# A change to a kernel

A Trainium2 kernel in raw Bass. Each change is traced through the code before it is run; then its result is given, and at the end why.

## The inputs

From the reference program:

~~~python
D_MODEL = 2048
BATCH = 1
SEQ = 256
DEPTH = 2
DEC_BATCH = 8
DEC_SEQ = 4
PAST_LEN = 2048
PAGE_SIZE = 128
EXPAND = 2
D_INNER = EXPAND * D_MODEL
N_AB = (DEPTH + 1) // 2
N_C = DEPTH // 2
CHUNK = 64
EPS = 1e-6
GLA_WIDTH = D_INNER // 2
GLA_HEADS = 4
GLA_DK = GLA_WIDTH // 2 // GLA_HEADS
GLA_DV = GLA_WIDTH // GLA_HEADS
GLA_QK = GLA_HEADS * GLA_DK
GLA_LOWRANK = 16
GLA_GATE_TEMP = 16.0
ML_WIDTH = D_INNER // 2
ML_HEADS = 4
ML_DK = ML_WIDTH // 2 // ML_HEADS
ML_DV = ML_WIDTH // ML_HEADS
ML_QK = ML_HEADS * ML_DK
ML_CONV = 4
AB_SPLITS = (GLA_QK, GLA_QK, GLA_WIDTH, GLA_WIDTH, GLA_LOWRANK,
             ML_QK, ML_QK, ML_WIDTH, ML_WIDTH, ML_WIDTH, ML_HEADS, ML_HEADS)
AB_IN = 2 * GLA_QK + 2 * GLA_WIDTH + GLA_LOWRANK + 2 * ML_QK + 3 * ML_WIDTH + 2 * ML_HEADS
SSD_HEAD_DIM = 64
SSD_HEADS = D_INNER // SSD_HEAD_DIM
SSD_GROUPS = 8
SSD_HPG = SSD_HEADS // SSD_GROUPS
SSD_STATE = 128
SSD_CONV = 4
SSD_CONV_DIM = D_INNER + 2 * SSD_GROUPS * SSD_STATE
~~~

The reference program's inputs, by name, type and shape:

~~~text
x_prompt: float32 [1, 256, 2048]
x_sample: float32 [8, 4, 2048]
state_gla: float32 [1, 8, 4, 256, 512]
state_mlstm_c: float32 [1, 8, 4, 256, 512]
state_mlstm_n: float32 [1, 8, 4, 256]
state_mlstm_m: float32 [1, 8, 4]
state_mlstm_conv: float32 [1, 8, 3, 2048]
state_ssm: float32 [1, 8, 64, 64, 128]
state_ssm_conv: float32 [1, 8, 3, 6144]
norm_ab: float32 [1, 2048]
w_in_ab: float32 [1, 2048, 14360]
gla_w_a2: float32 [1, 16, 1024]
gla_b_a: float32 [1, 1024]
gla_norm: float32 [1, 2048]
mlstm_conv_w: float32 [1, 4, 2048]
mlstm_conv_b: float32 [1, 2048]
mlstm_b_i: float32 [1, 4]
mlstm_b_f: float32 [1, 4]
mlstm_norm: float32 [1, 2048]
w_out_ab: float32 [1, 4096, 2048]
norm_c: float32 [1, 2048]
w_in_c: float32 [1, 2048, 10304]
ssd_conv_w: float32 [1, 4, 6144]
ssd_conv_b: float32 [1, 6144]
ssd_dt_bias: float32 [1, 64]
ssd_a_log: float32 [1, 64]
ssd_d: float32 [1, 64]
ssd_norm: float32 [1, 4096]
w_out_c: float32 [1, 4096, 2048]
final_norm: float32 [2048]
~~~

## The kernel

This version passes the check below. Parts that the changes do not touch are left out, as marked.

~~~python
from contextlib import ExitStack
import concourse.bass as bass
import numpy as np
from concourse import mybir
from concourse.alu_op_type import AluOpType as ALU
F32 = mybir.dt.float32
F32R = mybir.dt.float32r
U32 = mybir.dt.uint32
ACT = mybir.ActivationFunctionType
P = 128
D = 2048
TP, NB, TD = 256, 8, 4
TS = NB * TD
T = TP + TS
S0 = TP
KT = D // P
# ... lines 17 to 26 left out
C_NAB, C_NC, C_FN, C_GN, C_MN, C_BA, C_MCB = 0, 16, 32, 48, 64, 80, 88
# ... lines 28 to 31 left out
class Steps:
    def __init__(self, eng, sem):
        self.eng, self.sem, self.n = eng, sem, 0
    def then_wait(self, ins):
        ins.then_inc(self.sem, 1)
        self.n += 1
        self.eng.wait_ge(self.sem, self.n)
    def restart(self):
        self.eng.sem_clear(self.sem)
        self.n = 0
class Core:
    def __init__(self, nc, ctx):
        self.nc, self.ctx = nc, ctx
        sb, ps = self.sb, self.ps
        self.xn_hi = sb("xn_hi", [P, KT, T], F32R)
        self.xn_lo = sb("xn_lo", [P, KT, T], F32R)
# ... lines 48 to 50 left out
        self.ident = sb("ident", [P, P])
# ... lines 52 to 54 left out
        self.seg = sb("seg", [P, NB])
        self.fold = sb("fold", [P, TS])
        self.keep = sb("keep", [P, T])
        self.parT = sb("parT", [P, 640])
        self.bank = [ps(f"bank{i}", [P, 512]) for i in range(8)]
# ... lines 60 to 66 left out
def load_unit(sp, core, ws, quad, j, src):
    sp.wait_ge(ws["split"], quad * UNITS + (j + 1))
    sp.sem_inc(ws["turns"], 1)
# ... lines 70 to 74 left out
def split_lo_unit(dve, core, ws, quad, j):
    dve.wait_ge(ws["hi"], quad * UNITS + (j + 1))
    dve.tensor_tensor(core.w_lo[:, j], core.w_raw[:, j % RAW], core.w_hi[:, j].bitcast(F32),
                      ALU.subtract).then_inc(ws["split"], 1)
def project_unit(pe, core, ws, quad, j, hi, lo, kt0, banks, first, last):
    pe.wait_ge(ws["split"], quad * UNITS + (j + 1 + RAW))
    for m in range(2):
        for kk in range(UK):
# ... lines 83 to 85 left out
            e = last and j == UNITS - 1 and kk == UK - 1
# ... lines 87 to 96 left out
def rsqrt_act(act, out, var, steps):
    steps.then_wait(act.activation(out, var, ACT.Ln))
    return act.activation(out, out, ACT.Exp, scale=-0.5)
def rsqrt_newton(dve, r, var, tmp, steps):
    steps.then_wait(dve.tensor_tensor(tmp, r, r, ALU.mult))
    steps.then_wait(dve.scalar_tensor_tensor(tmp, tmp, -0.5, var, ALU.mult, ALU.mult))
    return dve.scalar_tensor_tensor(r, tmp, 1.5, r, ALU.add, ALU.mult)
def samples(ap, width=TD):
    return ap.rearrange("p (b t) -> p b t", t=width)
def samples2(ap, width=TD):
    return ap.rearrange("p k (b t) -> p k b t", t=width)
class NormJob:
    def __init__(self, core, sem, tag, xT, wcol, sq, var, r, tmp, y=None):
        self.core, self.xT, self.wcol, self.y = core, xT, wcol, y
# ... lines 111 to 116 stand in the diff
        sp.dma_start(dst[:, 4 * q:4 * q + 4], self.xT[:, 4 * q:4 * q + 4]).then_inc(self.stored[q], 16)
    def scalar_square(self, act, k, wait):
        if k >= 4:
            act.wait_ge(self.sq_free, k - 3)
        act.wait_ge(self.ready, wait)
        act.activation(self.sq[:, k % 4], self.xT[:, k], ACT.Square).then_inc(self.squared, 1)
    def vector_sum(self, dve, k, slot):
        dve.wait_ge(self.squared, k + 1)
        if isinstance(k, int) and k == 0:
            dve.tensor_copy(self.tmp[:], self.sq[:, slot]).then_inc(self.sq_free, 1)
        else:
            dve.wait_ge(self.sq_free, k)
            dve.tensor_tensor(self.tmp[:], self.tmp[:], self.sq[:, slot], ALU.add).then_inc(self.sq_free, 1)
    def tensor_total(self, pe, bank):
        pe.wait_ge(self.sq_free, KT)
        pe.matmul(bank[:, 0:T], self.core.ones[:], self.tmp[:], start=True, stop=True).then_inc(self.total, 1)
    def scalar_r(self, act, steps, then=None):
        act.wait_ge(self.var_ok, 1)
        rsqrt_act(act, self.r[:], self.var[:], steps).then_inc(self.r0, 1)
        if then is not None:
# ... lines 137 to 164 stand in the diff
        dve.tensor_tensor(c.xn_lo[:, k:k + 4], self.xT[:, k:k + 4], c.xn_hi[:, k:k + 4].bitcast(F32), ALU.subtract
                          ).then_inc(self.done, 1)
def gate_product(pe, core, hi, lo, out, normed, done):
    for k in range(KT):
        if k % 4 == 0:
            pe.wait_ge(normed, k // 4 + 1)
        pe.matmul(out, hi[:, k], core.xn_hi[:, k], start=k == 0, stop=False)
        pe.matmul(out, hi[:, k], core.xn_lo[:, k], start=False, stop=False)
        ins = pe.matmul(out, lo[:, k], core.xn_hi[:, k], start=False, stop=k == KT - 1)
    ins.then_inc(done, 1)
def gate_weights(core, ctx):
    return [core.sb("gate_" + n, [P, KT, 96], d, ctx) for n, d in (("w", F32), ("w_hi", F32R), ("w_lo", F32R))]
def setup(nc, core, io, scr, ws, gw):
    with ExitStack() as tmp:
        sb = lambda n, s, d=F32: core.sb(n, s, d, tmp)
        sem = lambda n: nc.alloc_semaphore(name="su_" + n)
        xr = sb("x_rows", [P, 3, D])
        xT = sb("su_xT", [P, KT, T])
        par = sb("par_rows", [P, 5, P])
        dsk = sb("d_skip", [32, 2])
        segw = sb("seg_wide", [P, 4, NB])
        sq, var, r, t1 = sb("su_sq", [P, 4, T]), sb("su_var", [P, T]), sb("su_r", [P, T]), sb("su_t", [P, T])
        x_in = [sem(f"x_in{q}") for q in range(4)]
        p_in, p_in_pool, made, dve_s, act_s, dex, tr, par_t = (
            sem(n) for n in ("par_in", "par_in_pool", "masks", "dve", "act", "d_wide", "x_turned", "par_turned"))
        ppar, msteps, gw_in, gw_hi, gw_lo, prod = (sem(n) for n in "par_pe pool gate_w_in gate_w_hi gate_w_lo product".split())
        norm = NormJob(core, sem, "norm", xT, C_NAB, sq, var, r, t1)
        block = tmp.enter_context(nc.Block())
        rows = lambda ap: ap.rearrange("o (t c) -> (o t) c", c=P)
        plan = [(rows(io["norm_ab"]), 0, 0), (rows(io["norm_c"]), 0, 16),
# ... lines 195 to 201 left out
        def _(sp):
# ... lines 203 to 210 left out
            for q in range(KT // 4):
                norm.store(sp, scr["x0T"], q)
        @block.gpsimd
        def _(pool):
            pool.memset(gw[0][:], 0.0).then_inc(msteps, 1)
            pool.memset(core.ident[:], 0.0)
            pool.memset(core.tri[:], 1.0)
            pool.memset(core.smask[:], 1.0)
            pool.memset(segw[:], 1.0).then_inc(msteps, 1)
            pool.wait_ge(msteps, 2)
            pool.affine_select(out=core.ident[:], in_=core.ident[:], compare_op=ALU.not_equal, fill=1.0,
                               base=0, pattern=[[-1, P]], channel_multiplier=1)
            pool.affine_select(out=core.tri[:], in_=core.tri[:], compare_op=ALU.is_ge, fill=0.0,
                               base=0, pattern=[[1, P]], channel_multiplier=-1)
            sm, sg = samples(core.smask[:]), segw[:]
            pool.affine_select(out=sm, in_=sm, compare_op=ALU.is_ge, fill=0.0, base=96,
                               pattern=[[TD, NB], [1, TD]], channel_multiplier=-1)
            pool.affine_select(out=sg, in_=sg, compare_op=ALU.is_ge, fill=0.0, base=0,
                               pattern=[[-TS, 4], [-TD, NB]], channel_multiplier=1).then_inc(msteps, 1)
            pool.wait_ge(msteps, 3)
            pool.affine_select(out=sm, in_=sm, compare_op=ALU.is_ge, fill=0.0, base=-96,
                               pattern=[[-TD, NB], [0, TD]], channel_multiplier=1)
            pool.affine_select(out=sg, in_=sg, compare_op=ALU.is_ge, fill=0.0, base=TD - 1,
                               pattern=[[TS, 4], [TD, NB]], channel_multiplier=-1).then_inc(made, 1)
            for src, slot, row in plan[6:]:
                pool.dma_start(par[row:row + src.shape[0], slot], src).then_inc(p_in_pool, 16)
# ... lines 237 to 242 stand in the diff
            dve.memset(core.ones[:], 1.0)
            st.then_wait(dve.memset(core.keep[:], 1.0))
            dve.memset(core.keep[:, 0:1], 0.0)
            dve.memset(samples(core.keep[:, S0:T])[:, :, 0:1], 0.0)
            for k in range(KT):
                dve.wait_ge(tr, k + 1)
                dve.tensor_copy(xT[:, k], core.bank[k % 4][:, 0:T]).then_inc(norm.ready, 1)
                if k >= 2:
# ... lines 251 to 275 stand in the diff
        @block.scalar
        def _(act):
            st = Steps(act, act_s)
            for src, slot, row in plan[:6]:
                act.dma_start(par[row:row + src.shape[0], slot], src).then_inc(p_in, 16)
            act.dma_start(dsk[:], io["ssd_d"].rearrange("o (t two) -> (o t) two", two=2)).then_inc(p_in, 16)
            for k in range(KT):
                norm.scalar_square(act, k, k + 1)
            act.wait_ge(gw_in, 48)
            act.activation(gw[1][:], gw[0][:], ACT.Copy).then_inc(gw_hi, 1)
            act.sem_inc(ws["used"], UNITS)
            norm.scalar_r(act, st, lambda: split_hi(act, core, ws, 0))
        @block.tensor
        def _(pe):
            pe.wait_ge(made, 1)
            for k in range(KT):
                if k % 4 == 0:
                    pe.wait_ge(x_in[k // 4], 48)
                if k >= 4:
                    pe.wait_ge(norm.ready, k - 3)
                c = slice(k * P, (k + 1) * P)
                b = core.bank[k % 4]
                pe.transpose(b[:, 0:P], xr[:, 0, c], core.ident[:])
                pe.transpose(b[:, P:2 * P], xr[:, 1, c], core.ident[:])
                pe.transpose(b[:, S0:T], xr[0:TS, 2, c], core.ident[0:TS, 0:TS]).then_inc(tr, 1)
            norm.tensor_total(pe, core.bank[4])
            pe.wait_ge(dex, 1)
            for s, n in ((0, 104), (1, 128), (2, 96), (3, 96), (4, 48)):
                if s >= 2:
                    pe.wait_ge(par_t, s - 1)
                pe.transpose(core.bank[6 + s % 2][:, (s // 2) * P:(s // 2) * P + n], par[0:n, s],
                             core.ident[0:n, 0:n]).then_inc(ppar, 1)
            pe.wait_ge(gw_lo, 1)
            gate_product(pe, core, gw[1], gw[2], core.bank[7][0:96, 0:T], norm.done, prod)
# ... lines 310 to 315 left out
class Gates0:
    def __init__(self, core, sem, io, out, scr, g, ctx, skip, gap):
        self.core, self.io, self.out, self.scr, self.g = core, io, out, scr, g
# ... lines 319 to 323 left out
        self.bif, self.m0, self.dex = sb("ml_bias", [4, 8]), sb("ml_m0", [4, NB]), sb("dec_exp", [4, NB])
# ... lines 325 to 328 left out
        (self.s_in, self.n_in, self.ag_d, self.gps, self.u_d, self.sp_d, self.fu_d, self.fl_d, self.rows_d, self.dx_d, self.tps,
         self.gc_d, self.saved, self.done) = (sem("g0_" + n) for n in (
             "small_in n_in ag gate_psum u softplus f_u f_softplus rows decay turned gcum saved done").split())
# ... lines 332 to 339 left out
    def gpsimd(self, pool):
        out, scr, m = self.out, self.scr, self.m
        pool.wait_ge(self.rows_d, 1)
        pool.dma_start(scr["ml_rows"], self.R[:]).then_inc(self.saved, 16)
        pool.dma_start(out["mm_p"][0].rearrange("b h -> h b"), m[:, TP - 1:TP]).then_inc(self.saved, 16)
        pool.dma_start(out["mm_s"][0].rearrange("b h -> h b"),
                       samples(m[:, S0:T])[:, :, TD - 1]).then_inc(self.saved, 16)
        pool.wait_ge(self.gc_d, 8)
        pool.dma_start(scr["gcum"], self.au[:]).then_inc(self.saved, 16)
        pool.wait_ge(self.saved, 64)
    def scalar(self, act, at, st):
        if at == (0, 0):
            act.wait_ge(self.fu_d, 1)
            st.then_wait(act.activation(self.fa[:], self.fr[:], ACT.Abs))
            st.then_wait(act.activation(self.fa[:], self.fa[:], ACT.Exp, scale=-1.0))
# ... lines 355 to 358 left out
        if at == (1, 0):
            st.then_wait(act.activation(self.au[:], self.au[:], ACT.Exp, scale=-1.0))
            act.wait_ge(self.rows_d, 1)
            act.activation(self.dex[:], self.R[:, R_DEC:R_N], ACT.Exp).then_inc(self.dx_d, 1)
        if at == (1, 1):
            act.activation(self.au[:], self.au[:], ACT.Ln, bias=1.0).then_inc(self.sp_d, 1)
    def tensor(self, pe, at):
        core, B = self.core, self.core.bank
# ... lines 367 to 374 left out
        if at == (0, 3):
            pe.wait_ge(self.n_in, 32)
            pe.wait_ge(self.u_d, 8)
            for t in range(16):
                pe.transpose(B[5][:, 24 * t:24 * t + 24], self.crow[:, t * P:(t + 1) * P], core.ident[0:24, 0:24])
            for t in range(8):
                i = pe.transpose(B[6][:, NB * t:NB * t + NB], self.g["nrow"][:, t * P:(t + 1) * P], core.ident[0:NB, 0:NB])
            i.then_inc(self.tps, 1)
        if at == (1, 3):
            pe.wait_ge(self.dx_d, 1)
            for j in range(3):
                pe.transpose(B[7][:, 4 * j:4 * j + 4], self.apad[:, j * P:(j + 1) * P], core.ident[0:4, 0:4])
            pe.transpose(B[7][0:NB, 16:20], self.dex[:], core.ident[0:4, 0:4]).then_inc(self.tps, 1)
    def vector(self, dve, at, st):
        core, g, B = self.core, self.g, self.core.bank
        ir, fr, fa, fc, a, am, M, m, big = (self.ir, self.fr, self.fa, self.fc, self.a, self.am, self.M, self.m, self.big)
        m0, R, apad, mn, au = self.m0, self.R, self.apad, self.mn, self.au
        if at is None:
            st.then_wait(dve.tensor_scalar(big[:], core.keep[0:4, :], 1.0, 3.0e38, ALU.subtract, ALU.mult))
# ... lines 394 to 398 left out
            dve.tensor_scalar(fr[:], fr[:], self.bif[:, 1:2], None, ALU.add).then_inc(self.fu_d, 1)
# ... lines 400 to 404 left out
        if at == (0, 2):
            dve.wait_ge(self.fu_d, 1)
            dve.wait_ge(self.fl_d, 1)
            st.then_wait(dve.scalar_tensor_tensor(fr[:], fr[:], 0.0, fa[:], ALU.min, ALU.subtract))
            st.then_wait(dve.tensor_tensor_scan(fc[:], core.keep[0:4, :], fr[:], 0.0, ALU.mult, ALU.add))
            dve.memset(apad[:, TP:384], 0.0)
            st.then_wait(dve.tensor_tensor(a[:], ir[:], fc[:], ALU.subtract))
# ... lines 412 to 416 left out
        if at == (0, 3):
            st.then_wait(dve.tensor_tensor_scan(M[:], big[:], am[:], 0.0, ALU.add, ALU.max))
            st.then_wait(dve.tensor_tensor(m[:], fc[:], M[:], ALU.add))
            Ms = samples(M[:, S0:T])
            last = Ms[:, :, TD - 1:TD].broadcast_to([4, NB, TD])
# ... lines 422 to 426 left out
            dve.tensor_tensor(R[:, R_DEC:R_N], m0[:], Ms[:, :, TD - 1], ALU.subtract).then_inc(self.rows_d, 1)
        if at == (1, 3):
            dve.wait_ge(self.sp_d, 1)
            st.then_wait(dve.scalar_tensor_tensor(mn[:], mn[:], 0.0, au[:], ALU.min, ALU.subtract))
        if at in ((2, 0), (2, 1)):
            for t in ((0, 1, 2, 3), (4, 5, 6, 7))[at[1]]:
                dve.tensor_tensor_scan(au[:, t], core.keep[:], mn[:, t], 0.0, ALU.mult, ALU.add).then_inc(self.gc_d, 1)
        if at == (2, 2):
# ... lines 435 to 439 left out
            dve.sem_inc(self.done, 1)
G_QI, G_QR, G_QE, G_KI, G_KF, G_N = 0, T, T + 192, T + 224, T + 608, 2 * T + 608
UPD = 16
def ab_mixers(nc, core, io, out, scr, g, ws):
    with ExitStack() as tmp:
        sb = lambda n, s, d=F32: core.sb(n, s, d, tmp)
        sem = lambda n: nc.alloc_semaphore(name="ab_" + n)
# ... lines 447 to 464 left out
        CP = 3 + TP + NB * 7
        CL = CP - 3
        oT, wide = sb("oT", [P, 4, T]), sb("wide", [P, 2, 4, CP])
# ... lines 468 to 486 left out
        gw = sb("out_dt_w", [P, KT, 64])
        cqf = cq[:].rearrange("p m c -> p (m c)")
        op.place([cqf[:, c:c + 2 * T].rearrange("p (m t) -> p m t", t=T) for c in (0, 2 * T)] + [Ek[:], kf[:]], *bufs[:2])
        rest = OutRest(nc, core, sem, io, out, scr, op, gw, *bufs[2:], None)
# ... lines 491 to 546 left out
        def pool_wait(pool, sm, value):
            pool.wait_ge(sm, value)
            pool.sem_inc(s["pool_w"], 1)
# ... lines 550 to 594 left out
        def _(pool):
            g0.gpsimd(pool)
            load_gates(pool, 0)
            pool_wait(pool, g0.done, 1)
# ... lines 599 to 682 left out
        def t_pv(pe, ml, h, H):
# ... lines 684 to 688 left out
            for f in range(4):
# ... lines 690 to 693 left out
                mm(bk[:, S0:T], state_rows(ml)[:, c], core.fold[:], start=False, stop=True).then_inc(s["o_psum"], 1)
# ... lines 695 to 787 left out
        def a_e0(act, part, h, st):
            if part == "gla":
                act.wait_ge(s["gates_taken"], h + 1)
                st.then_wait(act.activation(Ek[:], DD[:, :, 0:T], ACT.Exp, scale=-1.0 / 16))
                act.activation(DD[:], DD[:], ACT.Exp, scale=1.0 / 16).then_inc(s["e_exp"], 1)
# ... lines 793 to 801 left out
        def a_part(act, slot, ml, h, H, st):
            if slot == 0:
# ... lines 804 to 809 left out
                if ml:
                    act.wait_ge(s["o_ready"], H)
                    act.activation(sq, act_b[:, 4:8], ACT.Tanh, scale=0.5).then_inc(s["tanh_o"], 1)
                if not (isinstance(H, int) and H == 0):
                    act.wait_ge(s["o_ready"], H)
                act.activation(tz, act_b[:, 8:12], ACT.Tanh, scale=0.5).then_inc(s["tanh_z"], 1)
# ... lines 816 to 852 left out
        def _(act):
            st = Steps(act, s["act"])
            act.sem_inc(s["proj_free"], 2)
# ... lines 856 to 901 left out
        def v_gla_factors(dve, h, st):
# ... lines 903 to 905 left out
            prod = lambda c0, n, x: dve.tensor_tensor(DD[:, :, c0:c0 + n], DD[:, :, c0:c0 + n], x, ALU.mult)
# ... lines 907 to 917 left out
        def v_stacks(dve, ml, h, H, st):
            for stack, x, order in ((ks4, kf[:, :, S0:T], (0, 0, 1)), (vs4, act_b[:, (0 if ml else 4):(4 if ml else 8), S0:T], (0, 1, 0))):
# ... lines 920 to 925 left out
                st.then_wait(dve.tensor_tensor(r4[:, :, TS * i:TS * i + TS], x, stack[:, :, 0:TS], ALU.subtract))
# ... lines 927 to 973 left out
        def v_ml_factors(dve, h, st):
# ... lines 975 to 978 left out
            st.then_wait(dve.tensor_tensor(qe[:], qv[:, :, S0:T], mlb[:, R_M0:R_DEC].unsqueeze(1).broadcast_to([P, 2, TS]), ALU.mult))
# ... lines 980 to 991 left out
        def v_part(dve, slot, ml, h, H, st):
            if slot == 0:
# ... lines 994 to 1012 left out
                st.then_wait(dve.tensor_scalar(wn[:], core.parT[:, bass.ds(h * 4 + c0, 4)], 0.5, None, ALU.mult))
            if slot == 1:
# ... lines 1015 to 1018 left out
                dve.tensor_tensor(k3m[:], B[6][0:96, 0:DK].unsqueeze(1).broadcast_to([96, NB, DK]),
                                  core.seg[0:96].unsqueeze(2).broadcast_to([96, NB, DK]), ALU.mult).then_inc(s["k_rows"], 1)
                if ml:
# ... lines 1022 to 1025 left out
                    dve.sem_inc(s["ml_rows_used"], 1)
            if slot == 2 and ml:
# ... lines 1028 to 1033 left out
                dve.scalar_tensor_tensor(oT[:], sq, 1.0, oT[:], ALU.add, ALU.mult).then_inc(s["k_rest"], 1)
            if slot == 3:
                dve.wait_ge(s["o_sq"], H + 1)
                st.then_wait(dve.tensor_tensor(sq[:, 0:2], sq[:, 0:2], sq[:, 2:4], ALU.add))
                dve.tensor_tensor(sq[:, 0], sq[:, 0], sq[:, 1], ALU.add).then_inc(s["sq_sum"], 1)
                dve.wait_ge(s["rms"], H + 1)
                dve.tensor_scalar(var[:], B[6][:, 0:T], 1.0 / DV, EPS, ALU.mult, ALU.add).then_inc(s["var_ok"], 1)
                dve.wait_ge(s["tanh_z"], H + 1)
                dve.scalar_tensor_tensor(tz, tz, 1.0, act_b[:, 8:12], ALU.add, ALU.mult)
                if ml:
# ... lines 1044 to 1047 left out
                    dve.scalar_tensor_tensor(nout, g["nrow"][:, bass.ds(h * DK, DK)], g["dcol"][:, bass.ds(h, 1)],
                                             B[7][0:NB, DK:2 * DK], ALU.mult, ALU.add).then_inc(s["n_done"], 1)
# ... lines 1050 to 1055 left out
        def v_update(dve, H, i0, i1):
            for i in range(i0, i1):
                b, kt = i // 2, i % 2
                dve.wait_ge(s["upd"], H * UPD + (i + 1))
                dve.scalar_tensor_tensor(state[:, b, kt], state[:, b, kt], dec[:, kt, b:b + 1], B[4 + i % 4][:, :],
                                         ALU.mult, ALU.add).then_inc(s["upd_done"], 1)
# ... lines 1062 to 1078 left out
        def _(dve):
            st = Steps(dve, s["dve"])
            dve.sem_inc(s["upd_done"], 4)
            dve.memset(att[:], 0.0)
            st.then_wait(dve.memset(cq[:, :, 0:3], 0.0))
            for ml, h, q0, sml, sh, H in turns(dve):
# ... lines 1085 to 1124 left out
                if ml is not None:
                    dve.sem_inc(s["qk_used"], 1)
                    dve.sem_inc(s["e0"], 1)
                if ml:
                    dve.wait_ge(s["upd_done"], h * UPD + (4 * UPD + 4))
                    st.then_wait(dve.tensor_copy(dec[:], mlb[:, R_DEC:R_N].unsqueeze(1).broadcast_to([P, 2, NB])))
# ... lines 1131 to 1134 left out
class OutProj:
    def __init__(self, core, sem, io, scr, ws, last, par0):
        self.core, self.ws, self.last, self.par0 = core, ws, last, par0
        self.q0 = Q_OUT_C if last else Q_OUT_AB
        self.w = io["w_out_c" if last else "w_out_ab"][0].rearrange("(k p) c -> p k c", p=P)
        self.scr, self.x_src = scr, scr["x1T" if last else "x0T"]
# ... lines 1141 to 1145 left out
        self.pairs = [(core.bank[0], core.bank[1]), (core.bank[2], core.bank[3])]
    def place(self, slots, o2_hi, o2_lo):
        self.slots, self.o2_hi, self.o2_lo = slots, o2_hi, o2_lo
    def load_weights(self, sp, n, j):
        half, og = (n // OG, n % OG) if isinstance(n, int) else (1, n - OG)
        k = KT * half + UK * j
# ... lines 1152 to 1162 left out
    def low_o(self, dve, c):
        hi, lo = self.chunk(c)
        dve.wait_ge(self.o_high, c + 1)
        dve.tensor_tensor(lo, lo.bitcast(F32), hi.bitcast(F32), ALU.subtract).then_inc(self.o_split, 1)
# ... lines 1167 to 1173 left out
    def project(self, pe, n, j):
# ... lines 1175 to 1178 left out
        par = (n + self.par0) % 2 if isinstance(n, int) else None
        project_unit(pe, c, self.ws, n + self.q0, j, hi, lo, 0, self.pairs[par], True, True)
    def add_half(self, dve, og):
# ... lines 1182 to 1184 left out
        for m in range(2):
            ins = dve.tensor_tensor(x[:, m], pair[m][:, 0:T], x[:, m], ALU.add)
        ins.then_inc(self.summed, 1)
class OutRest:
    def __init__(self, nc, core, sem, io, out, scr, op, gw, xT, sq, var, r, t1, rows):
        self.nc, self.core, self.io, self.out, self.scr, self.op, self.gw = nc, core, io, out, scr, op, gw
        self.last, self.q0, self.xT, self.sq = op.last, op.q0 + OG, xT, sq
# ... lines 1192 to 1196 left out
        self.gw_in, self.gw_hi, self.gw_lo, self.prod = (sem("rest_" + n) for n in "gate_w_in gate_w_hi gate_w_lo product".split())
        self.wh, self.wl = (x[:].rearrange("p k t -> p (k t)")[:, 0:KT * 64].rearrange("p (k c) -> p k c", c=64)
                            for x in (op.o2_hi, op.o2_lo))
        self.norm = NormJob(core, sem, "rest_norm", xT, C_FN if self.last else C_NC, sq, var, r, t1, xT if self.last else None)
    def sync(self, sp):
        op, norm, io, out = self.op, self.norm, self.io, self.out
# ... lines 1203 to 1208 left out
        if self.last:
# ... lines 1210 to 1218 left out
                                     ).then_inc(self.saved[n % self.RS], 16)
            for i in range(self.RS):
                sp.wait_ge(self.saved[i], 16 * 12 // self.RS)
        else:
            for q in range(3):
                norm.store(sp, self.scr["x1T"], q)
            wc = io["w_in_c"][0].rearrange("(k p) c -> p k c", p=P)
            for j in range(UNITS):
                load_unit(sp, self.core, op.ws, Q_SSD, j, wc[:, UK * j:UK * j + UK, 4096:4096 + GW])
            norm.store(sp, self.scr["x1T"], 3)
    def gpsimd(self, pool):
        for i in range(4):
            pool.wait_ge(self.op.x_out[i], 32)
        pool.dma_start(self.xT[:], self.scr["xhT"]).then_inc(self.x_in, 16)
# ... lines 1233 to 1238 stand in the diff
            pe.wait_ge(op.summed, OG - 1 + og)
        else:
            pe.wait_ge(self.norm.ready, og * 2 - 2)
        for j in range(UNITS):
            if isinstance(og, int) and og == 0:
                pe.wait_ge(op.o_split, 4 + j + 1)
            project_unit(pe, self.core, op.ws, og + self.q0, j, op.o2_hi, op.o2_lo, 0, op.pairs[(par + op.par0) % 2], True, True)
    def tensor(self, pe):
        core, norm, xT = self.core, self.norm, self.xT
        B = core.bank
        self.t_group(pe, 0, 0)
        self.t_group(pe, 1, 1)
        with pe.Fori(1, OG // 2) as pr:
            self.t_group(pe, pr * 2, 0)
            self.t_group(pe, pr * 2 + 1, 1)
        norm.tensor_total(pe, B[4])
        if self.gw is not None:
            pe.wait_ge(self.gw_lo, 1)
# ... lines 1257 to 1263 stand in the diff
                        pe.wait_ge(self.y_rows[(n - 3) % 2], (n - 3) // 2 + 1)
                    for m in range(4):
                        w_ = P if j < 2 else TS
                        i = pe.transpose(B[5 + n % 3][0:w_, m * P:(m + 1) * P], xT[:, 4 * f + m, j * P:j * P + w_], core.ident[:])
                    i.then_inc(self.turned, 1)
    def rows_out(self, eng, copy, n):
        k = P if n % 3 < 2 else TS
        eng.wait_ge(self.turned, n + 1)
        if n >= self.RS:
            eng.wait_ge(self.saved[n % self.RS], 16 * (n // self.RS))
        copy(self.rows[0:k, n % self.RS], self.core.bank[5 + n % 3][0:k, :]).then_inc(self.y_rows[n % 2], 1)
    def a_squares(self, act, tiles, n):
        norm = self.norm
        for i in range(2):
            if not (isinstance(n, int) and n < 4):
                act.wait_ge(norm.sq_free, n + i - 3)
            act.wait_ge(norm.ready, n + i + 1)
            slot = (n + i) % 4 if isinstance(n, int) else tiles[1] + i
            act.activation(self.sq[:, slot:slot + 1], self.xT[:, bass.ds(n + i, 1)], ACT.Square).then_inc(norm.squared, 1)
    def scalar(self, act):
        core, ws, q0, norm = self.core, self.op.ws, self.q0, self.norm
        st = Steps(act, self.act_s)
# ... lines 1286 to 1288 left out
        with act.Fori(1, OG // 2 - 1) as pr:
            for par in range(2):
                split_hi(act, core, ws, pr * 2 + (q0 + par + 1))
                self.a_squares(act, (None, 2 * par), pr * 4 + 2 * par)
        for og in (OG - 2, OG - 1):
            if not (self.last and og == OG - 1):
                split_hi(act, core, ws, q0 + og + 1)
            self.a_squares(act, None, 2 * og)
        if self.gw is not None:
            act.wait_ge(self.gw_in, 16)
            act.wait_ge(ws["used"], (q0 + OG + 1) * UNITS)
            act.activation(self.wh, self.gw[:], ACT.Copy).then_inc(self.gw_hi, 1)
        norm.scalar_r(act, st)
        if self.last:
            for n in range(1, 12, 2):
                self.rows_out(act, lambda o, i: act.activation(o, i, ACT.Copy), n)
    def v_group(self, dve, og, par):
        op, norm = self.op, self.norm
        dve.wait_ge(op.ws["used"], og * UNITS + (self.q0 + 2) * UNITS)
        for m in range(2):
            x = self.xT[:, bass.ds(og * 2 + m, 1)].rearrange("p o t -> p (o t)")
            dve.tensor_tensor(x, op.pairs[(par + op.par0) % 2][m][:, 0:T], x, ALU.add).then_inc(norm.ready, 1)
    def v_sums(self, dve, n, slot):
        for i in range(2):
            self.norm.vector_sum(dve, n + i, slot + i)
    def vector(self, dve):
        core, ws, q0, norm = self.core, self.op.ws, self.q0, self.norm
        st = Steps(dve, self.dve_s)
        for og in range(2):
            split_lo(dve, core, ws, q0 + og + 1)
            if og == 0:
                dve.wait_ge(self.x_in, 16)
            self.v_group(dve, og, og)
            if og:
                self.v_sums(dve, 0, 0)
        with dve.Fori(1, OG // 2 - 1) as pr:
            for par in range(2):
                split_lo(dve, core, ws, pr * 2 + (q0 + par + 1))
                self.v_group(dve, pr * 2 + par, par)
                self.v_sums(dve, pr * 4 + (2 * par - 2), 2 - 2 * par)
        for og in (OG - 2, OG - 1):
            if not (self.last and og == OG - 1):
                split_lo(dve, core, ws, q0 + og + 1)
            self.v_group(dve, og, og % 2)
            self.v_sums(dve, 2 * og - 2, 2 - 2 * (og % 2))
        self.v_sums(dve, KT - 2, 2)
        if self.gw is not None:
# ... lines 1336 to 1342 stand in the diff
def rest_buffers(core, tag, ctx, last, skip):
    sb = lambda n, s, d=F32: core.sb(f"{tag}_{n}", s, d, ctx)
    o2_hi, o2_lo = sb("o_hi", [P, KT, T], F32R), sb("o_lo", [P, KT, T], F32R)
    if skip:
        sb("skip", [P, skip // 4])
    xT, sq = sb("xT", [P, KT, T]), sb("sq", [P, 4, T])
    var, r, t1 = (sb(n, [P, T]) for n in ("var", "r", "t1"))
    return o2_hi, o2_lo, xT, sq, var, r, t1, (sb("rows", [P, 4, 512]) if last else None)
K_C0, K_C1, K_CS, K_C01, K_D0, K_D1, K_DS, K_W0, K_W1, K_ES, K_N = range(11)
def layer1_buffers(core, ctx):
    return dict(hist=core.sb("ssd_history", [P, CT, 24], F32, ctx), cols=core.sb("ssd_cols", [P, K_N, SSD_H], F32, ctx))
class Gates1:
    def __init__(self, core, sem, io, scr, g, ctx, gap):
        self.core, self.io, self.scr, self.g = core, io, scr, g
        sb = lambda n, s, d=F32: core.sb("g1_" + n, s, d, ctx)
        self.crow, self.par = sb("conv_rows", [24, 6144]), sb("params", [64, 8])
# ... lines 1359 to 1362 left out
        (self.s_in, self.r_in, self.u_d, self.sp_d, self.wx_d, self.wx_e, self.pad_d, self.turned, self.nc_d, self.saved, self.hist,
         self.done) = (sem("g1_" + n) for n in
                       "small_in rows_in u softplus w_arg w_exp pad turned negc saved hist done".split())
    def sync(self, sp):
        io = self.io
        sp.dma_start(self.par[:, 0:1], io["ssd_dt_bias"].rearrange("o h -> h o")).then_inc(self.s_in, 16)
        sp.dma_start(self.par[:, 1:2], io["ssd_a_log"].rearrange("o h -> h o")).then_inc(self.s_in, 16)
        sp.dma_start(self.crow[:], io["state_ssm_conv"][0].rearrange("b t c -> (b t) c")).then_inc(self.r_in, 16)
    def gpsimd(self, pool):
        pool.wait_ge(self.nc_d, 1)
        pool.dma_start(self.scr["negc"], self.au[:]).then_inc(self.saved, 16)
        pool.wait_ge(self.pad_d, 1)
        pool.dma_start(self.scr["we"], self.we[:]).then_inc(self.saved, 16)
        pool.wait_ge(self.saved, 32)
        pool.wait_ge(self.done, 1)
    def scalar(self, act, k, st):
        if k == 0:
            act.wait_ge(self.s_in, 32)
            act.activation(self.par[:, 1:2], self.par[:, 1:2], ACT.Exp)
            act.wait_ge(self.u_d, 1)
            st.then_wait(act.activation(self.au[:], self.dt[:], ACT.Abs))
            st.then_wait(act.activation(self.au[:], self.au[:], ACT.Exp, scale=-1.0))
# ... lines 1385 to 1389 left out
    def tensor(self, pe, k):
        core, B = self.core, self.core.bank
        if k == 3:
            pe.wait_ge(self.r_in, 16)
            for t in range(CT):
                i = pe.transpose(B[5 + t // 16][:, 24 * (t % 16):24 * (t % 16) + 24], self.crow[:, t * P:(t + 1) * P],
                                 core.ident[0:24, 0:24])
            i.then_inc(self.turned, 1)
        if k == 5:
            pe.wait_ge(self.pad_d, 1)
            pe.wait_ge(self.hist, 1)
            for n in range(K_N):
                i = pe.transpose(B[5 + n // 8][:, 64 * (n % 8):64 * (n % 8) + 64], self.pad[:, n * P:(n + 1) * P],
                                 core.ident[0:64, 0:64])
            i.then_inc(self.turned, 1)
    def vector(self, dve, k, st):
        core, g, B = self.core, self.g, self.core.bank
        par, dt, au, c, keep2, wx = self.par, self.dt, self.au, self.c, self.keep2, self.wx
        pad, we, tot = self.pad, self.we, self.tot
        cs = samples(c[:, S0:T])
        if k is None:
            dve.memset(pad[:], 0.0)
            st.then_wait(dve.tensor_copy(keep2[:], core.keep[0:64]))
            dve.memset(keep2[:, P:P + 1], 0.0)
            dve.wait_ge(self.s_in, 32)
            dve.tensor_scalar(dt[:], B[4][0:64, 0:T], par[:, 0:1], None, ALU.add).then_inc(self.u_d, 1)
        if k == 1:
            dve.wait_ge(self.sp_d, 1)
            st.then_wait(dve.scalar_tensor_tensor(dt[:], dt[:], 0.0, au[:], ALU.max, ALU.add))
            st.then_wait(dve.tensor_scalar(c[:], dt[:], par[:, 1:2], None, ALU.mult))
            st.then_wait(dve.tensor_tensor_scan(c[:], keep2[:], c[:], 0.0, ALU.mult, ALU.add))
            dve.tensor_scalar(au[:], c[:], -1.0, None, ALU.mult).then_inc(self.nc_d, 1)
            dve.tensor_scalar(we[:, TS:2 * TS], c[:, S0:T], -1.0, None, ALU.mult)
            st.then_wait(dve.tensor_tensor(tot[:, 0:1], c[:, P - 1:P], c[:, TP - 1:TP], ALU.add))
            dve.tensor_scalar(wx[:, 0:P], c[:, 0:P], tot[:, 0:1], None, ALU.subtract)
            dve.tensor_scalar(wx[:, P:TP], c[:, P:TP], c[:, TP - 1:TP], None, ALU.subtract)
            dve.tensor_tensor(samples(wx[:, S0:T]), cs, cs[:, :, TD - 1:TD].broadcast_to([64, NB, TD]), ALU.subtract
                              ).then_inc(self.wx_d, 1)
        if k == 2:
            dve.tensor_copy(pad[:, 0:TP], c[:, 0:TP])
            dve.tensor_copy(pad[:, K_CS * P + 96:K_CS * P + P], c[:, S0:T])
            dve.tensor_scalar(pad[:, K_C01 * P:K_C01 * P + P], c[:, 0:P], c[:, P - 1:P], None, ALU.subtract)
            dve.tensor_copy(pad[:, K_D0 * P:K_D0 * P + TP], dt[:, 0:TP])
            dve.tensor_copy(pad[:, K_DS * P + 96:K_DS * P + P], dt[:, S0:T])
        if k == 3:
            dve.wait_ge(self.wx_e, 1)
            dve.tensor_tensor(pad[:, K_W0 * P:K_W0 * P + TP], wx[:, 0:TP], dt[:, 0:TP], ALU.mult)
            dve.tensor_copy(pad[:, K_ES * P:K_ES * P + P].rearrange("p (g t) -> p g t", g=4),
                            we[:, TS:2 * TS].unsqueeze(1).broadcast_to([64, 4, TS]))
            dve.tensor_tensor(we[:, 0:TS], wx[:, S0:T], dt[:, S0:T], ALU.mult).then_inc(self.pad_d, 1)
        if k == 4:
            dve.wait_ge(self.turned, 1)
            for i in range(3):
                ins = dve.tensor_copy(g["hist"][:, 16 * i:16 * i + 16].rearrange("p t c -> p (t c)"), B[5 + i][:, 0:384])
            ins.then_inc(self.hist, 1)
        if k == 6:
            dve.wait_ge(self.turned, 2)
            dve.tensor_copy(g["cols"][:, 0:8].rearrange("p n h -> p (n h)"), B[5][:, :])
            dve.tensor_copy(g["cols"][:, 8:K_N].rearrange("p n h -> p (n h)"), B[6][:, 0:64 * (K_N - 8)]).then_inc(self.done, 1)
def ssd_mixer(nc, core, io, out, scr, g, ws):
    with ExitStack() as tmp:
        sb = lambda n, s, d=F32: core.sb("ssd_" + n, s, d, tmp)
        sem = lambda n: nc.alloc_semaphore(name="ssd_" + n)
        CP = 3 + TP + NB * 7
# ... lines 1454 to 1484 left out
        full = [sem(f"bank{4 + i}_full") for i in range(4)]
        free = [sem(f"bank{4 + i}_free") for i in range(4)]
# ... lines 1487 to 1494 left out
        rest = OutRest(nc, core, sem, io, out, scr, op, None, *bufs[2:], rows)
# ... lines 1496 to 1513 left out
        def wait_free(eng, job, G):
            b, n = at(job, G)
            if not (isinstance(n, int) and n == 0):
                eng.wait_ge(free[b], n)
        def wait_read(eng, job, G):
            b, n = at(job, G)
            eng.wait_ge(free[b], n + 1)
        def wait_full(eng, job, G):
            b, n = at(job, G)
            eng.wait_ge(full[b], n + 1)
# ... lines 1524 to 1532 left out
        def load_group(sp, gg):
            for i in range(SL):
                if isinstance(gg, int) and gg == 0 and i == 0:
                    continue
                for j in range(UNITS):
                    k = slice(UK * j, UK * j + UK)
                    quad = gg * SL + (Q_SSD + i)
                    if i == 2:
                        srcs = [wv[:, k, bass.ds(gg * P + (8192 + 1024 * t), P)] for t in range(2)]
                        sp.wait_ge(ws["split"], quad * UNITS + (j + 1))
                        sp.sem_inc(ws["turns"], 1)
# ... lines 1544 to 1576 left out
        def pool_wait(pool, sm, value):
            pool.wait_ge(sm, value)
            pool.sem_inc(s["pool_w"], 1)
# ... lines 1580 to 1662 left out
        def t_brow(pe, G):
# ... lines 1664 to 1667 left out
            pe.transpose(bk[0:96, 256:384], bstack[:], core.ident[:]).then_inc(full_, 1)
# ... lines 1669 to 1724 left out
        def t_rms(pe, G):
            bk, full_ = fill("rms")
            wait_free(pe, "rms", G)
            pe.wait_ge(s["squared"], G * 4 + 4)
# ... lines 1729 to 1807 left out
        def a_step(act, k, G, st):
# ... lines 1809 to 1833 left out
            if k == 7:
                act.wait_ge(s["args"], G * 4 + 4)
                act.wait_ge(s["proj_free"], G * SL + SL)
                act.activation(zt, z[:], ACT.Tanh, scale=0.5).then_inc(s["tanh_z"], 1)
            if k == 13:
# ... lines 1839 to 1842 left out
                act.sem_inc(free[0], 1)
            if 13 <= k <= 16:
                q = k - 13
                act.wait_ge(s["gated"], G * 4 + (q + 1))
                act.activation(sq[:, q], y[:, q], ACT.Square, scale=0.5).then_inc(s["squared"], 1)
# ... lines 1848 to 1898 left out
        def v_prep(dve, k, gg, st):
# ... lines 1900 to 1914 left out
            if 12 <= k <= 15:
# ... lines 1916 to 1924 left out
                else:
                    ins.then_inc(s["conv"], 1)
                    dve.wait_ge(s["conv"], gg + 1)
                    dve.sem_inc(s["conv_in_used"], 1)
            if k == 17:
# ... lines 1930 to 1949 left out
                dve.tensor_tensor(bh[:, TS:2 * TS], b_, bstack[:, 0:TS], ALU.subtract).then_inc(s["stacks"], 1)
# ... lines 1951 to 1969 left out
        def v_update(dve, i, G, st):
# ... lines 1971 to 1975 left out
            dve.tensor_tensor(S, S, bk[:].rearrange("p (b n) -> p b n", n=P), ALU.add).then_inc(s["upd"], 1)
            dve.wait_ge(s["upd"], G * 8 + (i + 1))
            dve.sem_inc(free[at(f"u{i}", 0)[0]], 1)
# ... lines 1979 to 1986 left out
        def v_step(dve, k, G, st):
            if k == 0:
# ... lines 1989 to 1991 left out
                st.then_wait(dve.tensor_copy(dd[:], core.parT[:, bass.ds(G * 4 + C_D, 4)]))
                v_x(dve, 0, G)
                v_x(dve, 1, G)
            if k == 1:
# ... lines 1996 to 2002 left out
                dve.tensor_tensor(xsr[96:128].rearrange("p (h c) -> p h c", c=64), xsr[96:128].rearrange("p (h c) -> p h c", c=64),
                                  cc[96:128, K_DS].unsqueeze(2).broadcast_to([32, 8, 64]), ALU.mult).then_inc(s["xsd"], 1)
            if k == 2:
                dve.wait_ge(s["brow"], G + 1)
                bk = wait_full(dve, "brow", G)
                dve.tensor_tensor(b3m[:], bk[0:96, 256:384].unsqueeze(1).broadcast_to([96, NB, P]),
                                  core.seg[0:96].unsqueeze(2).broadcast_to([96, NB, P]), ALU.mult).then_inc(free[at("brow", 0)[0]], 1)
# ... lines 2010 to 2018 left out
            if k == 9:
                dve.wait_ge(s["tanh_z"], G + 1)
                st.then_wait(dve.scalar_tensor_tensor(zt, zt, 1.0, z[:], ALU.add, ALU.mult))
                dve.sem_inc(s["zg"], 1)
            if k == 11:
                bk = wait_full(dve, "inter", G)
                dve.tensor_tensor(irows.rearrange("p (h c) -> p h c", c=64), bk[:].rearrange("p (h c) -> p h c", c=64),
                                  cc[:, K_ES].unsqueeze(2).broadcast_to([P, 8, 64]), ALU.mult).then_inc(free[0], 1)
                wait_read(dve, "inter", G)
                dve.sem_inc(s["we_used"], 1)
# ... lines 2029 to 2032 left out
            if k == 18:
                bk = wait_full(dve, "rms", G)
                dve.tensor_scalar(var[:], bk[:, 0:T], 1.0 / 512, EPS, ALU.mult, ALU.add).then_inc(free[0], 1)
# ... lines 2036 to 2058 left out
        def _(dve):
# ... lines 2060 to 2062 left out
            dve.sem_inc(s["conv_in_used"], 1)
            for gg, G in turns(dve):
# ... lines 2065 to 2070 left out
                for i in range(SL):
                    for j in range(UNITS):
# ... lines 2073 to 2076 left out
                        if G is None:
                            g1.vector(dve, 4 * i + j, st)
                            if 4 * i + j == 6:
                                dve.wait_ge(g1.done, 1)
# ... lines 2081 to 2086 left out
def program(nc, io, out):
    with ExitStack() as ctx:
        ctx.enter_context(nc.allow_non_contiguous_dma(reason="a few columns of gates"))
        core = Core(nc, ctx)
        scr = {n: nc.dram_tensor(f"scr_{n}", s, F32).ap() for n, s in
# ... lines 2092 to 2094 left out
        with ExitStack() as layer:
            g = layer0_buffers(core, layer)
            with ExitStack() as early:
                gw = gate_weights(core, early)
# ... lines 2099 to 2115 left out
def kernel(**inputs):
# ... lines 2117 to 2120 left out
    for name in _INS:
        a = np.ascontiguousarray(inputs[name])
        arrays[f"in_{name}"] = a
        io[name] = nc.dram_tensor(f"in_{name}", a.shape, mybir.dt.from_np(a.dtype), kind="ExternalInput").ap()
# ... lines 2125 to 2128 left out
~~~

## The check

Each version is built for the chip and then run in the instruction-level simulator with its race detector on. The run must end, and the outputs must be finite and agree with the reference within bounds. A version can fail by a data race, a semaphore race, a deadlock, NaN or inf, wrong values, a read of memory that it has not written, or a refusal by the build. The simulator fills memory that was never written with NaN and refuses most reads of bytes that still belong to an earlier tile. The race detector takes semaphore waits and drains, with what follows from them, as order. Queue order serves between TensorE's matmuls and transposes, except in the row-tile case below; on another engine it does not order a compute instruction's write after an earlier compute instruction's read, whatever the distance. It also counts as data races, when nothing orders them, two engines on one PSUM bank and 32-partition quadrant, reads included; two matmuls from different row tiles of one tiling mode into one bank and quadrant; and two Pool instructions in which different Q7 cores both read or both write the same 16 partitions, the cores being counted from each operand's start partition. A wait on an engine's compute instruction covers its earlier compute instructions. Most reads of SBUF or PSUM bytes last written under another tensor's name are refused, padding included.

## Change 1, to the kernel above

~~~diff
--- before.py
+++ after.py
@@ -111,6 +111,7 @@
         self.sq, self.var, self.r, self.tmp = sq, var, r, tmp
         self.ready, self.squared, self.scaled, self.high, self.var_ok, self.r0, self.done, self.sq_free, self.total = (
             sem(f"{tag}_{n}") for n in "x_ready squared scaled high variance r_first normed sq_free total".split())
+        self.root, self.weighted, self.pool_scaled = sem(f"{tag}_root"), sem(f"{tag}_weighted"), sem(f"{tag}_pool_scaled")
         self.stored = [sem(f"{tag}_x_stored{q}") for q in range(KT // 4)]
     def store(self, sp, dst, q):
         sp.wait_ge(self.ready, 4 * q + 4)
@@ -137,28 +138,44 @@
             then()
         if self.y is None:
             for i in range(0, KT, 4):
-                act.wait_ge(self.scaled, i // 4 + 1)
+                act.wait_ge(self.pool_scaled if i % 8 else self.scaled, i // 8 + 1)
                 act.activation(self.core.xn_hi[:, i:i + 4], self.xT[:, i:i + 4], ACT.Copy).then_inc(self.high, 1)
-    def vector(self, dve, bank, steps):
+    def scale(self, eng, g, sem):
+        c = self.core
+        if self.y is None:
+            eng.wait_ge(self.stored[g], 16)
+        for k in range(4 * g, 4 * g + 4):
+            w = c.parT[:, self.wcol + k:self.wcol + k + 1]
+            x = self.xT[:, k]
+            ins = eng.scalar_tensor_tensor(x, x, w, self.r[:], ALU.mult, ALU.mult)
+        ins.then_inc(sem, 1)
+    def vector(self, dve, bank, steps, between=None):
         dve.wait_ge(self.total, 1)
         dve.tensor_scalar(self.var[:], bank[:, 0:T], 1.0 / D, EPS, ALU.mult, ALU.add).then_inc(self.var_ok, 1)
+        if between is not None:
+            between()
         dve.wait_ge(self.r0, 1)
         steps.then_wait(rsqrt_newton(dve, self.r[:], self.var[:], self.tmp[:], steps))
-        c = self.core
-        for k in range(KT):
-            if self.y is None and k % 4 == 0:
-                dve.wait_ge(self.stored[k // 4], 16)
-            w = c.parT[:, self.wcol + k:self.wcol + k + 1]
-            x = self.xT[:, k]
-            ins = dve.scalar_tensor_tensor(x, x, w, self.r[:], ALU.mult, ALU.mult)
-            if self.y is not None:
-                ins.then_inc(self.done, 1)
-            elif k % 4 == 3:
-                ins.then_inc(self.scaled, 1)
-            if self.y is None and k % 4 == 3 and k > 3:
-                self.rest(dve, k - 7)
+        dve.sem_inc(self.root, 1)
+        self.scale(dve, 0, self.scaled)
+        self.scale(dve, 2, self.scaled)
         if self.y is None:
-            self.rest(dve, KT - 4)
+            for g in range(4):
+                self.rest(dve, 4 * g)
+    def gpsimd(self, pool):
+        wide = lambda ap: ap.unsqueeze(2).broadcast_to([P, 4, T])
+        for g in (1, 3):
+            pool.wait_ge(self.squared, 4 * g + 4)
+            if self.y is None:
+                pool.wait_ge(self.stored[g], 16)
+            x = self.xT[:, 4 * g:4 * g + 4]
+            w = self.core.parT[:, self.wcol + 4 * g:self.wcol + 4 * g + 4]
+            pool.tensor_tensor(x, x, wide(w), ALU.mult).then_inc(self.weighted, 1)
+        pool.wait_ge(self.root, 1)
+        pool.wait_ge(self.weighted, 2)
+        for g in (1, 3):
+            x = self.xT[:, 4 * g:4 * g + 4]
+            pool.tensor_tensor(x, x, self.r[:].unsqueeze(1).broadcast_to([P, 4, T]), ALU.mult).then_inc(self.pool_scaled, 1)
     def rest(self, dve, k):
         c = self.core
         dve.wait_ge(self.high, k // 4 + 1)
@@ -237,6 +254,8 @@
             wv = io["w_in_ab"][0].rearrange("(k p) c -> p k c", p=P)
             for c, src, n in ((0, 6144, 16), (32, 14352, 4), (64, 14356, 4)):
                 pool.dma_start(gw[0][:, :, c:c + n], wv[:, :, src:src + n]).then_inc(gw_in, 16)
+            pool.wait_ge(par_t, 5)
+            norm.gpsimd(pool)
         @block.vector
         def _(dve):
             st = Steps(dve, dve_s)
@@ -251,25 +270,26 @@
                     norm.vector_sum(dve, k - 2, (k - 2) % 4)
             norm.vector_sum(dve, KT - 2, 2)
             norm.vector_sum(dve, KT - 1, 3)
-            dve.wait_ge(p_in, 16 * 7)
-            dve.wait_ge(p_in_pool, 16 * (len(plan) - 6))
-            dve.tensor_copy(par[96:128, 1].rearrange("p (two c) -> p two c", two=2),
-                            dsk[:].unsqueeze(2).broadcast_to([32, 2, 64])).then_inc(dex, 1)
-            dve.wait_ge(made, 1)
-            for q in range(1, 4):
-                st.then_wait(dve.tensor_tensor(segw[:, 0], segw[:, 0], segw[:, q], ALU.add))
-            dve.tensor_copy(core.seg[:], segw[:, 0])
-            st.then_wait(dve.tensor_copy(core.fold[:], core.ident[:, 0:TS]))
-            for q in range(1, 4):
-                st.then_wait(dve.tensor_tensor(core.fold[:], core.fold[:], core.ident[:, TS * q:TS * q + TS], ALU.add))
-            for s, n in ((0, 104), (1, 128), (2, 96), (3, 96), (4, 48)):
-                dve.wait_ge(ppar, s + 1)
-                dve.tensor_copy(core.parT[:, s * P:s * P + n], core.bank[6 + s % 2][:, (s // 2) * P:(s // 2) * P + n]
-                                ).then_inc(par_t, 1)
-            dve.wait_ge(par_t, 5)
-            dve.wait_ge(gw_hi, 1)
-            dve.tensor_tensor(gw[2][:], gw[0][:], gw[1][:].bitcast(F32), ALU.subtract).then_inc(gw_lo, 1)
-            norm.vector(dve, core.bank[4], st)
+            def masks_and_parameters():
+                dve.wait_ge(p_in, 16 * 7)
+                dve.wait_ge(p_in_pool, 16 * (len(plan) - 6))
+                dve.tensor_copy(par[96:128, 1].rearrange("p (two c) -> p two c", two=2),
+                                dsk[:].unsqueeze(2).broadcast_to([32, 2, 64])).then_inc(dex, 1)
+                dve.wait_ge(made, 1)
+                for q in range(1, 4):
+                    st.then_wait(dve.tensor_tensor(segw[:, 0], segw[:, 0], segw[:, q], ALU.add))
+                dve.tensor_copy(core.seg[:], segw[:, 0])
+                st.then_wait(dve.tensor_copy(core.fold[:], core.ident[:, 0:TS]))
+                for q in range(1, 4):
+                    st.then_wait(dve.tensor_tensor(core.fold[:], core.fold[:], core.ident[:, TS * q:TS * q + TS], ALU.add))
+                for s, n in ((0, 104), (1, 128), (2, 96), (3, 96), (4, 48)):
+                    dve.wait_ge(ppar, s + 1)
+                    dve.tensor_copy(core.parT[:, s * P:s * P + n], core.bank[6 + s % 2][:, (s // 2) * P:(s // 2) * P + n]
+                                    ).then_inc(par_t, 1)
+                dve.wait_ge(par_t, 5)
+                dve.wait_ge(gw_hi, 1)
+                dve.tensor_tensor(gw[2][:], gw[0][:], gw[1][:].bitcast(F32), ALU.subtract).then_inc(gw_lo, 1)
+            norm.vector(dve, core.bank[4], st, masks_and_parameters)
             dve.sem_inc(ws["split"], RAW)
             split_lo(dve, core, ws, 0)
             dve.wait_ge(norm.done, KT // 4)
@@ -1233,6 +1253,7 @@
         if self.gw is not None:
             pool.dma_start(self.gw[:], self.io["w_in_c"][0].rearrange("(k p) c -> p k c", p=P)[:, :, 10240:10304]).then_inc(self.gw_in, 16)
             pool.wait_ge(self.gw_in, 16)
+        self.norm.gpsimd(pool)
     def t_group(self, pe, og, par):
         op = self.op
         if isinstance(og, int) and og < 2:
@@ -1257,7 +1278,7 @@
             gate_product(pe, core, self.wh, self.wl, B[4][0:64, 0:T], norm.done, self.prod)
         if self.last:
             for f in range(4):
-                pe.wait_ge(norm.done, 4 * f + 4)
+                pe.wait_ge(norm.pool_scaled if f % 2 else norm.scaled, f // 2 + 1)
                 for j in range(3):
                     n = 3 * f + j
                     if n >= 3:
@@ -1336,7 +1357,10 @@
             dve.wait_ge(self.gw_hi, 1)
             dve.tensor_tensor(self.wl, self.gw[:], self.wh.bitcast(F32), ALU.subtract).then_inc(self.gw_lo, 1)
         norm.vector(dve, core.bank[4], st)
-        dve.wait_ge(norm.done, KT if self.last else KT // 4)
+        if self.last:
+            dve.wait_ge(norm.scaled, 2)
+        else:
+            dve.wait_ge(norm.done, KT // 4)
         if self.last:
             for n in range(0, 12, 2):
                 self.rows_out(dve, dve.tensor_copy, n)
~~~

### Trace

1. Hunks in order.
 - NormJob gains three semaphores: `root`, `weighted`, `pool_scaled`.
 - `scalar_r` copies into `xn_hi` now wait on `scaled` or `pool_scaled`.
 - A new `scale` covers four columns of `xT`. `vector` takes `between`, increments `root`, scales groups 0 and 2, then runs four `rest` calls. A new `gpsimd` method handles groups 1 and 3 of `xT`, with `parT` and `r`.
 - Setup's Pool stream ends with `pool.wait_ge(par_t, 5)` and `norm.gpsimd(pool)`.
 - Setup's Vector block moves mask and parameter work into `masks_and_parameters`, run after the variance.
 - OutRest's `gpsimd` ends with `self.norm.gpsimd(pool)`.
 - The last layer's transposes and its Vector wait use `scaled`/`pool_scaled` in place of `done`.

2. ACT's counts. `self.pool_scaled if i % 8 else self.scaled, i // 8 + 1` gives: i=0, scaled 1; i=4, pool_scaled 1; i=8, scaled 2; i=12, pool_scaled 2. Vector raises `scaled` once per `scale` call, groups 0 then 2. Pool raises `pool_scaled` for g=1, then g=3. Each count names the right group. In `scale` only the fourth instruction increments, and a wait on it covers the three before it.

3. Pool's first write. Is `xT[:, 4:8]` free of readers when `pool.tensor_tensor(x, x, wide(w), ALU.mult)` runs? Its writers in setup are Vector copies with `norm.ready`; ACT waits `self.ready` for each k, squares, and raises `squared`. g=1 waits squared 8 (k=0..7 finished), g=3 waits 16. That carries both Vector's writes and ACT's reads. The remaining reader is the SP store, and `pool.wait_ge(self.stored[g], 16)` waits for its full count. In the last layer there is no store of `xT`, and `y` is set, so skipping that wait leaves only ACT and Vector, both behind `squared`.

4. The same access in OutRest while loops still run. At squared 8, Vector and ACT may be on columns 8 and up. `v_group` touches `og * 2 + m`, so group 1 was finished at og=3, and ACT reads only `n + i` at 8 or above. The ranges are disjoint. The Pool DMA into `xT` was waited by Vector through `x_in` before its first add, so that DMA is also ordered.

5. Weights. Setup's `parT` comes from five Vector copies, each raising `par_t`; Pool waits 5. wcol is 0, so g=1 reads columns 4:8 and g=3 columns 12:16, all inside the first 104 written columns. OutRest uses columns 16 to 47, also written in setup's block. The operand is [P,4], then [P,4,1], broadcast to [P,4,T]: SBUF, fp32, partition dimension untouched. No PSUM operand reaches Pool.

6. Pool's second multiply. It reads its own first result: `pool.wait_ge(self.weighted, 2)` covers both groups, which the Trainium skill's GPSIMD page would ask for if cores crossed partitions; here every operand starts at partition 0 anyway. It reads `r`: Vector's last Newton step goes through `steps.then_wait(...)`, so the step is complete before `dve.sem_inc(self.root, 1)`. Nothing printed writes `r` again within the job. Vector also reads `r` then, and these two reads, of SBUF by Vector and Pool, do not conflict.

7. `rest` for groups Pool wrote. `rest(dve, 4)` waits high 2; ACT raised that after waiting pool_scaled 1, so Pool's write reaches Vector through ACT. `rest(dve, 0)` waits high 1 after scaled 1. `done` still reaches 4, with the k-th increment for group k, which suits `gate_product`'s `k // 4 + 1`.

8. Setup reordering: can the streams block each other? PE issues `tensor_total` before `pe.wait_ge(dex, 1)`, and the total needs only sq_free 16 from the vector sums. So Vector gets `total`, writes `var`, then raises `dex`, copies five parameter blocks, and waits `gw_hi`. ACT raises `gw_hi` after the squares and `gw_in` 48, before its `var_ok` wait. Pool's gate DMAs precede its `par_t` wait, so gw_in does not depend on Vector. PE waits gw_lo, raised inside the closure, then `done`. No cycle appears.

9. PSUM in the new order. While Vector reads bank 4 for `var`, PE writes banks 6 and 7 only. PE's s=2 still waits par_t 1, s=3 par_t 2, s=4 par_t 3. The gate product in bank 7 waits gw_lo, which follows `dve.wait_ge(par_t, 5)`. Banks 4, 6 and 7 are kept apart.

10. `var`, `tmp`, steps. Newton reads `var` after r0, and ACT waited var_ok before it, so Vector's write is covered. Newton overwrites `tmp`, which PE read for the total; Vector waited `total`. The closure uses the same `st` object, so its count continues without a gap.

11. Vector in-place scaling. ACT's squares of groups 0 and 2 are behind `squared` 16 in the vector sums, and the stores behind stored[0] and stored[2]. Vector's own earlier `xT` writes are older than `var`, so r0 covers them too.

12. Layer 0's OutRest: stored[3] comes after `load_unit` for all units of Q_SSD, which wait on `split`. Pool now needs stored[3] before any pool_scaled, so Vector stalls at rest(4) meanwhile. Are the splits needed done before? Vector issues `split_lo(dve, core, ws, q0 + og + 1)` through og = OG-1, ahead of `norm.vector`, and ACT's `split_hi` likewise precedes `scalar_r`. SP's progress depends on nothing after the norm. The older code also required stored[3] before finishing.

13. Last layer. PE: f=0 scaled 1, f=1 pool_scaled 1, f=2 scaled 2, f=3 pool_scaled 2. Each is the group transposed. From n=3 PE waits `y_rows`; Vector starts row copies after scaled 2, which depends on no PE transpose, so even n proceed, and ACT takes odd n after `scalar_r`. With y set, `done` is no longer raised; the printed waiters on it (setup's Vector block, gate_product, the non-last branch) exclude this layer. SP's lines 1210 to 1218 are left out.

14. Semaphores: nine more across three jobs, against the 256 on the core that the Trainium skill's overview gives, of which some are reserved. The total cannot be formed because several lists are left out. The three names are distinct per tag, and each is raised by one engine only. `scale` runs only on Vector, so no unsupported Pool form arises.

15. Arithmetic: (x·w)·r on Pool against Vector's fused x·w·r, both fp32, and each group is scaled exactly once.

16. Weighing: no fault found in the printed lines. The riskiest new access is Pool's early in-place write to groups 1 and 3, closed by `pool.wait_ge(self.squared, 4 * g + 4)` and the `stored[g]` wait; the unformed semaphore total and hidden SP lines leave some doubt. The forecast is that the version passes.

Verdict before the run: it passes the check (chance of passing: 85 in 100).

### Result

The version passed the check.

## Why change 1 passed

A near version failed with a data race:

~~~text
RaceCondition: Single-core race (core 0)
WRITE(oa_xT) without proper synchronization with prior op READ(oa_xT) which is Activation instruction #620, but this WRITE is only synchronized with Activation instructions through #619.
Prior Instruction I-8174 : ACT Activation wait:S[ab_rest_norm_x_ready]>=15 out=[dt.float32@oa_sq_set+576:[[1152, 128], [1, 288]]] in=[dt.float32@oa_xT_set+4032:[[4608, 128], [1, 288]], 0, 1, 0] func=ActivationFunctionType.Square  update:S[ab_rest_norm_squared]++1
[cut]
~~~

From that version to this one:

~~~diff
--- before.py
+++ after.py
@@ -166,5 +166,5 @@
         wide = lambda ap: ap.unsqueeze(2).broadcast_to([P, 4, T])
         for g in (1, 3):
-            pool.wait_ge(self.ready, 4 * g + 4)
+            pool.wait_ge(self.squared, 4 * g + 4)
             if self.y is None:
                 pool.wait_ge(self.stored[g], 16)
~~~

The riskiest place is Pool's early in-place write, `pool.tensor_tensor(x, x, wide(w), ALU.mult)`, to columns that Vector, ACT and SP have just used. The rule, from the code and the message, is that a write needs order, by semaphore waits or drains with what follows from them, after each other engine's last earlier read of those bytes. `ready` is raised by Vector's writes of `xT`; it does not cover ACT's last squares of the group, which read afterwards. `squared` is raised by each Square, and ACT reaches it only after `act.wait_ge(norm.ready, n + i + 1)`, so one wait covers Vector's write and ACT's read.

The near version waited on `ready`. Its message names Activation #620, func Square, waiting `ab_rest_norm_x_ready` for 15 and reading `oa_xT` at offset 4032. As 4032 / 288 = 14, this is column 14, in group 3 (columns 12 to 15). The write's instruction is not shown, but only Pool's wait differs between the two versions, so it is Pool's first multiply for g=3, which there waited for ready 16 and `stored[3]`, neither of which covers the Square of column 14. The cover through #619 likely came through `ready` itself: before its last adds Vector issues `split_lo`, whose units wait `hi`, and ACT issues the matching `split_hi` just before this Square. With squared 16, every Square through column 15 has completed.

The trace in hindsight. Step 3 decided it: squared 8 and squared 16 cover both Vector's writes and ACT's reads, and `stored[g]` covers SP's store. Those counts recount correctly, as do the 2 and 2 of steps 2 and 13 and the nine semaphores of step 14.

Step 9 is false in "PE writes banks 6 and 7 only": PE is held at `pe.wait_ge(dex, 1)`, and Vector raises `dex` after the variance read, so PE writes nothing then. Its conclusion stands.

Step 12 rests partly on left-out lines of SP's stream, step 13 on SP's lines in the last layer, and step 14 on semaphore lists. The pass settles those doubts for the build and simulator; the chip was not run.

To carry over. When an engine is given an early in-place write, check that its wait counts the last reader of those bytes, not only the producer; a reader's semaphore covers both where that reader itself waited on the producer.
